# A change to a kernel

A Trainium2 kernel in raw Bass. Each change is traced through the code before it is run; then its result is given, and at the end why.

## The inputs

From the reference program:

~~~python
D_MODEL = 1024
BATCH = 1
SEQ = 1024
DEPTH = 2
DEC_BATCH = 8
DEC_SEQ = 1
PAST_LEN = 256
PAGE_SIZE = 128
MLSTM_HEADS = 4
MLSTM_DV = D_MODEL // 2 // MLSTM_HEADS
MLSTM_DK = MLSTM_DV // 2
MLSTM_CHUNK = 128
FOX_HEADS = 8
FOX_DH = D_MODEL // 2 // FOX_HEADS
Q_BLOCK = 128
RWKV_DH = 64
RWKV_HEADS = D_MODEL // RWKV_DH
RWKV_DECAY_RANK = 64
RWKV_A_RANK = 64
RWKV_G_RANK = 128
FFN_HIDDEN = -(-8 * D_MODEL // (3 * 256)) * 256
EPS = 1e-6
GN_EPS = 64e-5
IN_SIZES = (MLSTM_HEADS * MLSTM_DK, MLSTM_HEADS * MLSTM_DK, MLSTM_HEADS * MLSTM_DV, MLSTM_HEADS * MLSTM_DV,
            MLSTM_HEADS, MLSTM_HEADS, FOX_HEADS * FOX_DH, FOX_HEADS * FOX_DH, FOX_HEADS * FOX_DH, FOX_HEADS)
IN_COLS = sum(IN_SIZES)
MIX_WIDTH = MLSTM_HEADS * MLSTM_DV + FOX_HEADS * FOX_DH
kernel_name = 'mlstm_fox_rwkv7_hybrid_step'
~~~

The reference program's inputs, by name, type and shape:

~~~text
x_prompt: float32 [1, 1024, 1024]
x_sample: float32 [8, 1, 1024]
cache_fox_k: float32 [1, 20, 128, 8, 64]
cache_fox_v: float32 [1, 20, 128, 8, 64]
cache_fox_lf: float32 [1, 20, 128, 8]
state_mlstm_c: float32 [1, 8, 4, 64, 128]
state_mlstm_n: float32 [1, 8, 4, 64]
state_mlstm_m: float32 [1, 8, 4]
state_rwkv_s: float32 [1, 8, 16, 64, 64]
state_rwkv_shift: float32 [1, 8, 1024]
page_table: int32 [8, 2]
norm_g: float32 [2, 4, 1024]
hyb_w_in: float32 [1, 1024, 3088]
mlstm_i_bias: float32 [1, 4]
mlstm_f_bias: float32 [1, 4]
mlstm_out_g: float32 [1, 512]
fox_f_bias: float32 [1, 8]
hyb_w_out: float32 [1, 1024, 1024]
rwkv_mix: float32 [1, 6, 1024]
rwkv_w_r: float32 [1, 1024, 1024]
rwkv_w_k: float32 [1, 1024, 1024]
rwkv_w_v: float32 [1, 1024, 1024]
rwkv_w_o: float32 [1, 1024, 1024]
rwkv_w0: float32 [1, 1024]
rwkv_w1: float32 [1, 1024, 64]
rwkv_w2: float32 [1, 64, 1024]
rwkv_a0: float32 [1, 1024]
rwkv_a1: float32 [1, 1024, 64]
rwkv_a2: float32 [1, 64, 1024]
rwkv_g1: float32 [1, 1024, 128]
rwkv_g2: float32 [1, 128, 1024]
rwkv_k_k: float32 [1, 1024]
rwkv_k_a: float32 [1, 1024]
rwkv_r_k: float32 [1, 16, 64]
rwkv_ln_w: float32 [1, 1024]
rwkv_ln_b: float32 [1, 1024]
ffn_w_gate: float32 [2, 1024, 2816]
ffn_w_up: float32 [2, 1024, 2816]
ffn_w_down: float32 [2, 2816, 1024]
~~~

## The kernel

This version passes the check below. Parts that the changes do not touch are left out, as marked.

~~~python
import math
from contextlib import ExitStack
import numpy as np
import concourse.bass as bass
from concourse import mybir
F32 = mybir.dt.float32
F32R = mybir.dt.float32r
I32 = mybir.dt.int32
ALU = mybir.AluOpType
ACT = mybir.ActivationFunctionType
AX = mybir.AxisListType
P = 128
D = 1024
TP = 1024
NS = 8
T = TP + NS
# ... lines 17 to 31 left out
FH, DH = 8, 64
# ... lines 33 to 38 left out
    def __init__(self, sem, names, before=None):
        self.sem, self.names, self.before = sem, list(names), before or (lambda n: 0)
    def __getitem__(self, name):
        return self.names.index(name) + 1
    def of(self, name, n):
        return n * len(self.names) + self[name] + self.before(n)
    def chain(self, eng, ins, name, n=None):
        ins.then_inc(self.sem, 1)
        eng.wait_ge(self.sem, (self[name] if n is None else self.of(name, n)) + START)
class Order:
    def __init__(self, sem, names, ahead, first, end, items):
        self.sem, self.value, self.done = sem, {}, 0
        for k in range(first, end):
            for name, stage in (x.split(":") for x in names.split()):
                if 0 <= k + ahead[stage] < items:
                    self.value[name, k + ahead[stage]] = len(self.value) + 1
    def of(self, name, n):
        return self.value[name, n] + START
    def turn(self, name, n):
        self.done += 1
        assert self.value[name, n] == self.done, (name, n)
        return 1
def decoder_step(nc, io):
    with ExitStack() as ctx:
# ... lines 63 to 71 left out
        def sem(name):
            sems.append(ctx.enter_context(nc.semaphore(name)))
            return sems[-1]
# ... lines 75 to 80 left out
        ones = sb("ones", [P, P])
        base_xT = take(KT * T * 4)
        xT = nc.alloc_sbuf_tensor_at("xT", [P, KT, T], F32, offset=base_xT)
# ... lines 84 to 94 left out
        def at(region, name, shape, offset, dt=F32):
# ... lines 96 to 116 left out
        sq = at("s", "sq", [P, 2, T], 0)
# ... lines 118 to 122 left out
        PS = ctx.enter_context(nc.psum_tensor("PS", [P, 8, 512], F32))
# ... lines 124 to 689 left out
        def ff_vector(dve, l, norm, n):
# ... lines 691 to 710 left out
            def weight_sum(name, i):
                part = lambda x: ff_part(x, i)
# ... lines 713 to 1221 left out
                dve.wait_ge(EA.sem, EA["rs"] + START)
# ... lines 1223 to 1605 left out
        def fox_tensor(pe):
# ... lines 1607 to 1628 left out
            def turn(j, e, c, n):
                name = turn_name(j, e, c)
                pe.wait_ge(FA.sem, FA[f"E{j}.{e}"] + START)
                ring_free(pe, name)
                for i in range(n):
                    ins = nc.tensor.transpose(PS[:, ring_bank(name), P * i:P * i + P], fx_x[j % 2][:, e, P * (c + i):P * (c + i) + P], ident[:, :])
                ins.then_inc(FT.sem, 1)
# ... lines 1636 to 1648 left out
            def spread(i):
                ring_free(pe, f"R{i}")
                pe.wait_ge(FV.sem, FV[f"inv{4 * i + 3}"] + START)
                for b in range(4):
                    for e in range(2):
                        ins = mm(PS[f_half(e), ring_bank(f"R{i}"), P * b:P * b + P], fx_inv[:, 4 * i + b, e:e + 1].broadcast_to([P, DH]), ident[:, :],
                                 start=True, stop=True)
                ins.then_inc(FT.sem, 1)
# ... lines 1657 to 1908 left out
        RW = {n: i * D for i, n in enumerate("rkvsag")}
# ... lines 1910 to 2229 left out
        NG = 2
        GP = RH // 2 // NG
        GH = 2 * GP
        ITEMS = NT * NG
        W4 = GP * P
        LEVELS = (2, 4, 8, 16)
        half = lambda e: slice(DH * e, DH * e + DH)
# ... lines 2237 to 2241 left out
        def room(name, shape, arena="regions"):
            offset, end = arenas[arena]
            arenas[arena][0] += (4 * int(np.prod(shape[1:])) + 31) // 32 * 32
            assert arenas[arena][0] <= end, (name, arenas[arena][0] - end)
            return nc.alloc_sbuf_tensor_at(name, shape, F32, offset=offset)
        free_at = {}
        f_in = {}
        for n in "rksav":
            free_at[n] = arenas["xT"][0]
            f_in[n] = room(f"f_{n}", [P, 2, GP, P], "xT")
        f_cs, f_iP, f_kk, f_ns, f_b, f_t, f_kp, f_rk = (room(f"f_{n}", [P, GP, P]) for n in "cs iP kk ns b t kp rk".split())
        f_Pe = room("f_Pe", [P, GP, P + 1])
        f_A, f_R = room("f_A", [P, 2, GP, P]), room("f_R", [P, 3, GP, P])
        f_B, f_K = room("f_B", [P, GP, P]), room("f_K", [P, GP, P])
        f_bv, f_g = room("f_bv", [P, 4, GP, P]), room("f_g", [P, 2, GP, P])
        w_rk = room("w_rk", [P, 2 * GP, P])
        t_V, t_B, t_K = (room(f"t_{n}", [P, slots_, W4]) for n, slots_ in (("V", 3), ("B", 2), ("K", 2)))
# ... lines 2259 to 2265 stand in the diff
        q_o = [room(f"q_o{x}", [P, GP, P], a) for x, a in enumerate(("w_hi0", "w_lo1"))]
# ... lines 2267 to 2272 stand in the diff
        z_in = {n: room(f"z_{n}", [P, 8, NS]) for n in "ka"}
        z_ns, z_rk = room("z_ns", [P, 8, NS]), room("z_rk", [P, 8, NS])
        EN = "srvgpkbewl"
        z_all = room("z_all", [P, len(EN), 8, NS], "xT")
# ... lines 2277 to 2279 left out
        VR = DH // VP
        e_t = room("e_t", [HD, VR, DH], "w_hi0")
        e_S = room("e_S", [HD, DH, DH])
# ... lines 2283 to 2288 left out
        QA = Steps(sem("e_act"), "w sq ln rs".split())
        QV = Steps(sem("e_dve"), [f"{x}.{v}" for v in range(VP) for x in "ta sa sw sb s1 vk s2 tr y".split()] + "mu1 mu2 yc yw yb ye yg yt".split())
        s_kept = [buf[half(0), :, :, :].rearrange("v e q k -> v (e q k)") for buf in (q_rhs, q_u)]
        d_bd = {m: nc.alloc_sbuf_tensor_at(f"d_bd{m}", [P, P], F32, offset=free_at["v"] + 2048 + 512 * i) for i, m in enumerate((2, 4, 8, 16))}
        d_lev = {m: nc.alloc_sbuf_tensor_at(f"d_lev{m}", [P, P], F32, offset=free_at["a"] + 512 * i) for i, m in enumerate((1, 2, 4, 8, 16))}
        d_bd[1], d_bd[32], d_bd[64] = ident, m_bd32, m_bd64
        SC = {n: sem(f"sc_{n}") for n in "region s_out z_in s_turned s_copied".split()}
        in_a, in_b, out_st = ([sem(f"sc_{n}{x}") for x in range(2)] for n in ("in_a", "in_b", "out_st"))
# ... lines 2297 to 2315 stand in the diff
            return vecs[:, VEC[name] + GP * g:VEC[name] + GP * g + GP].rearrange("p (q o) -> p q o", o=1).broadcast_to([P, GP, P])
        def per_col(name):
            return vecs[:, VEC[name]:VEC[name] + 8].rearrange("p (k o) -> p k o", o=1).broadcast_to([P, 8, NS])
        def every(mask, n):
            return mask[:, :].rearrange("p (o t) -> p o t", o=1).broadcast_to([P, n, mask.shape[1]])
        def state_rows(state, j):
            return state[0].rearrange("b (kb k4 e) v k -> kb e k4 b (v k)", kb=2, e=2)[j // 2, j % 2]
        def scan_sync(sp):
# ... lines 2324 to 2329 left out
            for k in range(-4, ITEMS + 1):
                n, m, o = k + 4, k + 3, k - 1
                part = lambda name, j: tile(rw[RW[name] + W4 * (j % NG):RW[name] + W4 * (j % NG) + W4, P * (j // NG):P * (j // NG) + P])
                if 0 <= m < ITEMS:
# ... lines 2334 to 2336 left out
                    if m >= 2:
                        sp.wait_ge(BP.sem, BP.of("ptV", m - 2))
                        sp.wait_ge(BV.sem, BV.of("bv", m - 2))
                    sp.dma_start(f_in["v"][:, m % 2, :, :], part("v", m)).then_inc(in_b[m % 2], 16)
                if 0 <= k < ITEMS:
                    if k >= 2:
                        sp.wait_ge(BG.sem, BG.of("o", k - 2))
                    sp.dma_start(f_g[:, k % 2, :, :], part("g", k)).then_inc(in_g[k % 2], 16)
# ... lines 2345 to 2357 left out
                    sp.wait_ge(ZV.sem, ZV["tr"] + START)
# ... lines 2359 to 2373 left out
                if k == ITEMS:
                    sp.wait_ge(out_st[0], 16 * (ITEMS // 2) + START)
                    sp.wait_ge(e_out, 16 * 12 + START)
                    sp.wait_ge(BP.sem, BP.of("pY", ITEMS - 1))
                    mix_early(sp, 1, mix2)
                    for g in range(NG):
                        sp.wait_ge(SC["s_copied"], g + 1 + START)
                        sp.dma_start(io["p_rwkv_s"][0, 0, GH * g:GH * g + GH].rearrange("h v k -> v h k"),
                                     s_kept[g].rearrange("v (h k) -> v h k", k=DH)).then_inc(SC["s_out"], 16)
                if o >= 0:
                    c, g = item(o)
                    sp.wait_ge(BG.sem, BG.of("o", o))
                    sp.dma_start(tile(mix2[W4 * g:W4 * g + W4, P * c:P * c + P]), q_o[o % 2][:, :, :]).then_inc(out_st[o % 2], 16)
            sp.wait_ge(SC["s_out"], 16 * NG + START)
            sp.wait_ge(out_st[1], 16 * (ITEMS // 2) + START)
        def blocks_gpsimd(pool):
            for i in range(NZ):
                pool.wait_ge(z_out[i], 16 * 24 // NZ + START)
            for m in (2, 4, 8, 16, 32, 64):
                view = d_bd[m][:, :].rearrange("p (q i) -> p q i", i=m)
                GM.chain(pool, pool.affine_select(out=view, in_=ones[:, :].rearrange("p (q i) -> p q i", i=m), compare_op=ALU.is_ge, fill=0.0,
                                                  base=0, pattern=[[-m, P // m], [0, m]], channel_multiplier=1), f"bd{m}a")
                GM.chain(pool, pool.affine_select(out=view, in_=view, compare_op=ALU.is_ge, fill=0.0,
                                                  base=m - 1, pattern=[[m, P // m], [0, m]], channel_multiplier=-1), f"bd{m}b")
            GM.chain(pool, pool.affine_select(out=m_strict[:, :], in_=ones[:, :], compare_op=ALU.is_ge, fill=0.0,
                                              base=-1, pattern=[[1, P]], channel_multiplier=-1), "strict")
        def levels_gpsimd(pool):
            tt = nc.gpsimd.tensor_tensor
# ... lines 2402 to 2407 stand in the diff
            kk = vecs[:, VEC["rwkv_k_k"]:VEC["rwkv_k_k"] + 2 * GP]
            GM.chain(pool, tt(c_kk2[:, :], kk, kk, ALU.mult), "kk2")
            GM.chain(pool, tt(w_kk[:, :, :], every(m_bd64, 2 * GP), c_kk2[:, :].rearrange("p (k o) -> p k o", o=1).broadcast_to([P, 2 * GP, P]), ALU.mult), "wkk")
            GM.chain(pool, pool.memset(m_reset[:, :, :], 1.0), "ones")
            GM.chain(pool, pool.memset(m_reset[:, :, 0:1], 0.0), "reset")
        def masks_vector(dve):
            tt, ts = nc.vector.tensor_tensor, nc.vector.tensor_scalar
            dve.wait_ge(GM.sem, GM["reset"] + START)
# ... lines 2416 to 2420 left out
        def scan_gpsimd(pool):
# ... lines 2422 to 2427 left out
            for k in range(-3, ITEMS + 1):
                p, s, i, o = k + 3, k + 2, k + 1, k - 1
                live_p, live_s, live_i, live_o = p < ITEMS, 0 <= s < ITEMS, 0 <= i < ITEMS, 0 <= o
                x = s % 2
                if live_s:
                    pool.wait_ge(BG.sem, BG.of("kp", s))
                    if s:
                        pool.wait_ge(BP.sem, BP.of("pbon", s - 1))
                    tt(f_rk[:, :, :], f_in["r"][:, x, :, :], f_kp[:, :, :], ALU.mult).then_inc(BG.sem, BG.turn("rk", s))
                if live_i:
                    pool.wait_ge(BA.sem, BA.of("rkc", i))
                    tt(g_RK[:, i % 2, :, :], g_RK[:, i % 2, :, :], every(m_incl, GH), ALU.mult).then_inc(BG.sem, BG.turn("rkm", i))
                if live_s:
                    pool.wait_ge(BA.sem, BA.of("pe0", s))
                    if s >= 3:
                        pool.wait_ge(BP.sem, BP.of("pY", s - 3))
                    tt(f_R[:, s % 3, :, :], f_in["r"][:, x, :, :], f_Pe[:, :, 1:P + 1], ALU.mult).then_inc(BG.sem, BG.turn("R", s))
# ... lines 2445 to 2447 left out
                    tt(f_b[:, :, :], f_kk[:, :, :], f_in["a"][:, x, :, :], ALU.mult).then_inc(BG.sem, BG.turn("b", s))
                if k == -1:
                    pool.wait_ge(SC["z_in"], 96 + START)
                    tt(z_kk[:, :, :], z_in["k"][:, :, :], per_col("rwkv_k_k"), ALU.mult).then_inc(ZP.sem, 1)
                    tt(z_rk[:, :, :], z_in["r"][:, :, :], per_col("rwkv_r_k"), ALU.mult).then_inc(ZP.sem, 1)
                if live_i:
# ... lines 2454 to 2463 stand in the diff
                    split_w(pool, 0, plan["out1"][0], KT, sum(plan["out1"]) + 1)
                if live_o:
                    pool.wait_ge(BA.sem, BA.of("ygn", o))
# ... lines 2467 to 2469 left out
                    tt(q_o[o % 2][:, :, :], q_y[:, :, :], f_bv[:, o % 4, :, :], ALU.add).then_inc(BG.sem, BG.turn("sum", o))
                if live_p:
# ... lines 2472 to 2474 left out
                    tt(f_kp[:, :, :], f_in["k"][:, p % 2, :, :], f_t[:, :, :], ALU.mult).then_inc(BG.sem, BG.turn("kp", p))
                if live_o:
                    pool.wait_ge(BG.sem, BG.of("sum", o))
                    pool.wait_ge(in_g[o % 2], in_g_before[o % 2] + 16 * (o // 2 + 1) + START)
                    tt(q_o[o % 2][:, :, :], q_o[o % 2][:, :, :], f_g[:, o % 2, :, :], ALU.mult).then_inc(BG.sem, BG.turn("o", o))
        def scan_tensor(pe):
            mm = nc.tensor.matmul
            def turn(src):
                for q in range(GP):
                    ins = nc.tensor.transpose(PS[:, 4, P * q:P * q + P], src[:, q, :], ident[:, :])
                return ins
# ... lines 2486 to 2491 left out
            def scores(b, left, right):
                for q in range(GP):
                    for e in range(2):
                        ins = mm(PS[:, b + e, P * q:P * q + P], left[half(e), q, :], right[half(e), q, :], start=True, stop=True)
                return ins
            def level_T(C, X):
                for h in range(GH):
                    for r in range(4):
                        ins = mm(PS[quad(r), 2, 32 * h:32 * h + 32], C[quad(r), h, :], X[quad(r), 0, h, :], start=True, stop=True)
                return ins
            def level_X(X):
                for h in range(GH):
# ... lines 2504 to 2509 stand in the diff
                pe.wait_ge(psum_free[u], plan["out1"][u] + START)
            for k in range(-3, ITEMS + 1):
                s, i, n, o = k + 2, k + 1, k, k - 1
                live_s, live_i, live_n, live_o = 0 <= s < ITEMS, 0 <= i < ITEMS, 0 <= n < ITEMS, 0 <= o
                x = n % 2
                S = q_S[:, n % NG, (n // NG) % 2, :, :]
                Xi, Xn = i_X[:, i % 2, :, :, :], i_X[:, n % 2, :, :, :]
# ... lines 2517 to 2525 stand in the diff
                    pe.wait_ge(BV.sem, BV.of("K", i))
                    pe.wait_ge(BA.sem, BA.of("nc", i))
                    pe.wait_ge(BA.sem, BA.of("n", i))
                    scores(0, f_K, f_A[:, i % 2, :, :]).then_inc(BP.sem, BP.turn("pAK", i))
                if live_n:
                    pe.wait_ge(BA.sem, BA.of("w21", n))
                    pe.wait_ge(BG.sem, BG.of("xad", n))
                    for h in range(GH):
                        ins = mm(PS[half(1), 2, DH * h:DH * h + DH], g_N[half(0), x, h, DH:P], i_Xa[half(0), h, :], start=True, stop=True)
                    ins.then_inc(BP.sem, BP.turn("pT64", n))
                if live_i:
                    pe.wait_ge(BG.sem, BG.of("rk", i))
                    pe.wait_ge(BA.sem, BA.of("tB", i))
                    if i == 0:
                        pe.wait_ge(GM.sem, GM["wrk"] + START)
                    if k == 1:
                        pe.wait_ge(ZA.sem, ZA["sq"] + START)
# ... lines 2543 to 2547 left out
                        pe.wait_ge(ZV.sem, ZV["bv"] + START)
                    head_sums(w_rk, f_rk, i % NG).then_inc(BP.sem, BP.turn("pbon", i))
                    pe.wait_ge(BG.sem, BG.of("R", i))
# ... lines 2551 to 2581 stand in the diff
                        pe.wait_ge(BV.sem, BV.of("tr", n))
                    level_X(Xi).then_inc(BP.sem, BP.turn("pX2", i))
                    pe.wait_ge(BV.sem, BV.of("bv", i))
                    turn(f_K).then_inc(BP.sem, BP.turn("ptK", i))
                    pe.wait_ge(BV.sem, BV.of("rb", i))
                    scores(0, f_K, f_R[:, i % 3, :, :]).then_inc(BP.sem, BP.turn("pRK", i))
                if live_s:
                    pe.wait_ge(BA.sem, BA.of("sq", s))
                    if s:
                        pe.wait_ge(BA.sem, BA.of("tK", s - 1))
                    head_sums(w_kk, f_ns, s % NG).then_inc(BP.sem, BP.turn("pkk", s))
                if live_i:
                    pe.wait_ge(BV.sem, BV.of("x2", i))
                    level_T(i_C[:, 2, :, :], Xi).then_inc(BP.sem, BP.turn("pT4", i))
                if live_o:
                    pe.wait_ge(BA.sem, BA.of("y", o))
                    sums(m_cen, q_y, 5).then_inc(BP.sem, BP.turn("pcen", o))
                if live_i:
                    pe.wait_ge(BA.sem, BA.of("t4", i))
                    level_X(Xi).then_inc(BP.sem, BP.turn("pX4", i))
# ... lines 2602 to 2610 stand in the diff
                    level_T(i_C[:, 3, :, :], Xi).then_inc(BP.sem, BP.turn("pT8", i))
                if live_o:
                    pe.wait_ge(BA.sem, BA.of("ysq", o))
                    if live_s:
                        pe.wait_ge(BV.sem, BV.of("ss", s))
                    elif live_i:
                        pe.wait_ge(BA.sem, BA.of("tK", i))
                    sums(m_bd64, q_sq, 4).then_inc(BP.sem, BP.turn("pvar", o))
                if live_i:
                    pe.wait_ge(BA.sem, BA.of("t8", i))
# ... lines 2621 to 2631 stand in the diff
                            col = slice(P * q + DH * e, P * q + DH * e + DH)
                            ins = mm(PS[half(e), 7, DH * q:DH * q + DH], t_B[:, x, col], q_u[:, e, q, :], start=False, stop=True, skip_group_check=True)
                    ins.then_inc(BP.sem, BP.turn("pBU", n))
                if live_s:
                    pe.wait_ge(in_b[s % 2], 16 * (s // 2 + 1) + START)
                    if live_o:
                        pe.wait_ge(BA.sem, BA.of("yln", o))
                    else:
                        pe.wait_ge(BV.sem, BV.of("ss", s))
                    turn(f_in["v"][:, s % 2, :, :]).then_inc(BP.sem, BP.turn("ptV", s))
                if live_i:
                    pe.wait_ge(BV.sem, BV.of("x8", i))
                    level_T(i_C[:, 4, :, :], Xi).then_inc(BP.sem, BP.turn("pT16", i))
                if live_n:
                    pe.wait_ge(BG.sem, BG.of("rkm", n))
# ... lines 2647 to 2652 left out
                if live_i:
                    pe.wait_ge(BA.sem, BA.of("t16", i))
                    level_X(Xi).then_inc(BP.sem, BP.turn("pX16", i))
# ... lines 2656 to 2659 left out
                        pe.wait_ge(BA.sem, BA.of("rkc", s - 1))
                    scores(0, f_B, f_A[:, s % 2, :, :]).then_inc(BP.sem, BP.turn("pN", s))
# ... lines 2662 to 2671 left out
                    ins.then_inc(BP.sem, BP.turn("pT32", i))
                if live_s:
                    pe.wait_ge(BA.sem, BA.of("tV", s))
                    turn(f_B).then_inc(BP.sem, BP.turn("ptB", s))
# ... lines 2676 to 2679 left out
                    ins.then_inc(BP.sem, BP.turn("pY", n))
            pe.wait_ge(BV.sem, BV.of("S", ITEMS - 1))
# ... lines 2682 to 2685 left out
        def scan_scalar(act):
# ... lines 2687 to 2690 left out
            for k in range(-3, ITEMS + 1):
                p, s, i, n, o = k + 3, k + 2, k + 1, k, k - 1
                live_p, live_s, live_i, live_n, live_o = p < ITEMS, 0 <= s < ITEMS, 0 <= i < ITEMS, 0 <= n < ITEMS, 0 <= o
                g, x = s % NG, s % 2
                def keep_T(m):
                    act.wait_ge(BP.sem, BP.of(f"pT{m}", i))
                    nc.scalar.copy(wide(i_T[:, :, :]), PS[:, 2, 0:32 * GH]).then_inc(BA.sem, BA.turn(f"t{m}", i))
                if live_i:
                    act.wait_ge(BP.sem, BP.of("ptV", i))
                    nc.scalar.copy(t_V[:, i % 3, :], PS[:, 4, :]).then_inc(BA.sem, BA.turn("tV", i))
                    act.wait_ge(BP.sem, BP.of("pN", i))
# ... lines 2702 to 2706 left out
                if live_n:
                    act.wait_ge(BP.sem, BP.of("pT32", n))
                    nc.scalar.copy(wide(i_T[:, :, :]), PS[:, 2, 0:32 * GH]).then_inc(BA.sem, BA.turn("t32", n))
                if live_i:
                    nc.scalar.copy(g_N[:, i % 2, :, :], two_banks(0)).then_inc(BA.sem, BA.turn("n", i))
                if live_n:
                    act.wait_ge(BP.sem, BP.of("pX32", n))
                    act.wait_ge(BG.sem, BG.of("diag", n))
                    nc.scalar.copy(i_Xa[quad(1), :, quad(0)], PS[quad(1), 3, 0:32 * GH].rearrange("p (h t) -> p h t", t=32)).then_inc(BA.sem, BA.turn("w21", n))
                if live_i:
                    act.wait_ge(BP.sem, BP.of("ptB", i))
                    nc.scalar.copy(t_B[:, i % 2, :], PS[:, 4, :]).then_inc(BA.sem, BA.turn("tB", i))
                if live_n:
# ... lines 2720 to 2726 stand in the diff
                    if s:
                        act.wait_ge(BG.sem, BG.of("kp", s - 1))
                    for q in range(GP):
                        ins = AC(f_t[:, q, :], f_in["a"][:, x, q, :], ACT.Identity, scale=vec("rwkv_k_a", GP * g + q), bias=c_oka[:, GP * g + q:GP * g + q + 1])
                    ins.then_inc(BA.sem, BA.turn("t", s))
                if live_n:
                    act.wait_ge(BV.sem, BV.of("dm", n))
                    AC(c_D[:, n % 2, :], c_dm[:, :], ACT.Exp, scale=-C0).then_inc(BA.sem, BA.turn("D", n))
# ... lines 2735 to 2747 left out
                if live_s:
                    act.wait_ge(BV.sem, BV.of("cc", s))
                    if s:
                        act.wait_ge(BV.sem, BV.of("A", s - 1))
                        act.wait_ge(BG.sem, BG.of("R", s - 1))
                    AC(f_Pe[:, :, 1:P + 1], f_cs[:, :, :], ACT.Exp, scale=-C0)
                    AC(f_Pe[:, :, 0:1], c_mid[:, s % 4, :].rearrange("p (q o) -> p q o", o=1), ACT.Exp, scale=C0).then_inc(BA.sem, BA.turn("pe0", s))
                if live_i:
                    act.wait_ge(BP.sem, BP.of("ptK", i))
                    nc.scalar.copy(t_K[:, i % 2, :], PS[:, 4, :]).then_inc(BA.sem, BA.turn("tK", i))
                if live_o:
                    act.wait_ge(BP.sem, BP.of("pY", o))
                    if o:
                        act.wait_ge(BG.sem, BG.of("sum", o - 1))
                    nc.scalar.copy(q_y[:, :, :], bank(5)).then_inc(BA.sem, BA.turn("y", o))
# ... lines 2763 to 2768 stand in the diff
                    AC(f_ns[:, :, :], f_ns[:, :, :], ACT.Ln, scale=2.0 ** 20).then_inc(BA.sem, BA.turn("ln", s))
                if live_o:
                    act.wait_ge(BP.sem, BP.of("pcen", o))
                    AC(q_sq[:, :, :], bank(5), ACT.Square).then_inc(BA.sem, BA.turn("ysq", o))
                if live_s:
                    act.wait_ge(BA.sem, BA.of("ln", s))
                    AC(f_ns[:, :, :], f_ns[:, :, :], ACT.Exp, scale=-0.5, bias=SHIFT_C).then_inc(BA.sem, BA.turn("rs", s))
                    if s:
# ... lines 2777 to 2782 stand in the diff
                    act.wait_ge(ZV.sem, ZV["ss"] + START)
                    AC(z_ns[:, :, :], z_ns[:, :, :], ACT.Ln, scale=2.0 ** 20).then_inc(ZA.sem, 1)
                    act.wait_ge(ZA.sem, ZA["ln"] + START)
                    AC(z_ns[:, :, :], z_ns[:, :, :], ACT.Exp, scale=-0.5, bias=SHIFT_C).then_inc(ZA.sem, 1)
                if live_o:
                    act.wait_ge(BP.sem, BP.of("pvar", o))
                    AC(q_rs[:, :, :], bank(4), ACT.Ln, scale=1.0 / DH, bias=GN_C).then_inc(BA.sem, BA.turn("yln", o))
                    act.wait_ge(BA.sem, BA.of("yln", o))
                    AC(q_rs[:, :, :], q_rs[:, :, :], ACT.Exp, scale=-0.5).then_inc(BA.sem, BA.turn("yrs", o))
                if live_p:
# ... lines 2793 to 2795 left out
                    AC(f_ns[:, :, :], f_in["k"][:, p % 2, :, :], ACT.Square).then_inc(BA.sem, BA.turn("sq", p))
                if live_i:
                    keep_T(16)
                if live_o:
# ... lines 2800 to 2803 left out
                    ins.then_inc(BA.sem, BA.turn("ygn", o))
            for g in range(NG):
                act.wait_ge(SC["s_turned"], g + 1 + START)
                nc.scalar.copy(s_kept[g], PS[0:DH, 6 + g, :]).then_inc(SC["s_copied"], 1)
        def sample_update(dve, j):
# ... lines 2809 to 2813 left out
            S, t = e_S[:, rows, :], e_t[:, :, :]
# ... lines 2815 to 2847 left out
            dve.wait_ge(QA.sem, QA["rs"] + START)
# ... lines 2849 to 2853 left out
        def scan_vector(dve):
# ... lines 2855 to 2857 left out
            for k in range(-3, ITEMS + 1):
                s, i, n, o = k + 2, k + 1, k, k - 1
                live_s, live_i, live_n, live_o = 0 <= s < ITEMS, 0 <= i < ITEMS, 0 <= n < ITEMS, 0 <= o
# ... lines 2861 to 2872 left out
                    dve.wait_ge(BA.sem, BA.of("iP", i))
# ... lines 2874 to 2880 left out
                    dve.wait_ge(BP.sem, BP.of("pBU", o))
# ... lines 2882 to 2886 left out
                        dve.wait_ge(BA.sem, BA.of("iP", s - 1))
# ... lines 2888 to 2890 left out
                if live_i:
# ... lines 2892 to 2894 left out
                    dve.wait_ge(BP.sem, BP.of("pAK", i))
# ... lines 2896 to 2899 left out
                    nc.vector.transpose(wide(i_X[:, i % 2, 0, :, :]), wide(i_X[:, i % 2, 1, :, :])).then_inc(BV.sem, BV.turn("xt", i))
                if live_o:
                    dve.wait_ge(BV.sem, BV.of("st", o))
                    dve.wait_ge(BA.sem, BA.of("D", o))
                    tt(new, new, column(c_D[:, o % 2, :]).broadcast_to([P, GP, DH]), ALU.mult).then_inc(BV.sem, BV.turn("S", o))
                if live_s:
                    dve.wait_ge(BV.sem, BV.of("mid", s))
                    tt(f_cs[:, :, :], f_cs[:, :, :], column(c_mid[:, s % 4, :]).broadcast_to([P, GP, P]), ALU.subtract).then_inc(BV.sem, BV.turn("cc", s))
# ... lines 2908 to 2916 left out
                if k == 2:
                    dve.wait_ge(ZA.sem, ZA["rs"] + START)
# ... lines 2919 to 2924 left out
                    tt(z_bv[:, :, :], PS[:, 4, 0:8 * NS].rearrange("p (k t) -> p k t", t=NS), z_in["v"][:, :, :], ALU.mult).then_inc(ZV.sem, 1)
                if k == 4:
                    dve.wait_ge(ZV.sem, ZV["bv"] + START)
# ... lines 2928 to 2934 stand in the diff
                        tt(c_dm[:, :], c_mid[:, n % 4, :], c_mid[:, s % 4, :], ALU.add).then_inc(BV.sem, BV.turn("dm", n))
                    else:
                        nc.vector.tensor_copy(c_dm[:, :], c_mid[:, n % 4, :]).then_inc(BV.sem, BV.turn("dm", n))
                if k == ITEMS - 1:
                    sample_mean(dve)
                if live_i:
                    dve.wait_ge(BP.sem, BP.of("pbon", i))
                    dve.wait_ge(in_b[i % 2], 16 * (i // 2 + 1) + START)
                    if i >= 4:
                        dve.wait_ge(BG.sem, BG.of("sum", i - 4))
                    tt(f_bv[:, i % 4, :, :], bank(4), f_in["v"][:, i % 2, :, :], ALU.mult).then_inc(BV.sem, BV.turn("bv", i))
                    dve.wait_ge(BP.sem, BP.of("pRB", i))
                    tt(g_RB[:, i % 2, :, :], two_banks(0), every(m_incl, GH), ALU.mult).then_inc(BV.sem, BV.turn("rb", i))
                piece(2)
                if live_i:
                    add_X(2, i)
                piece(3)
                if live_i:
                    turn_X(2, i)
                piece(4)
                piece(5)
                if live_s:
# ... lines 2957 to 2964 stand in the diff
                if live_i:
                    turn_X(4, i)
                if live_s:
                    dve.wait_ge(BA.sem, BA.of("rs", s))
                    if s:
                        dve.wait_ge(BG.sem, BG.of("b", s - 1))
                        dve.wait_ge(BV.sem, BV.of("A", s - 1))
                    for q in range(GP):
# ... lines 2973 to 2980 stand in the diff
                    if s:
                        dve.wait_ge(BP.sem, BP.of("pRK", s - 1))
                    tt(f_K[:, :, :], f_kp[:, :, :], f_iP[:, :, :], ALU.mult).then_inc(BV.sem, BV.turn("K", s))
                if live_i:
                    add_X(8, i)
                    turn_X(8, i)
                if live_o:
                    dve.wait_ge(BA.sem, BA.of("yrs", o))
# ... lines 2989 to 2992 left out
                if live_s:
                    dve.wait_ge(BV.sem, BV.of("kkn", s))
                    dve.wait_ge(BA.sem, BA.of("pe0", s))
                    stt(f_A[:, x, :, :], f_kk[:, :, :], -1.0, f_Pe[:, :, 0:P], ALU.mult, ALU.mult).then_inc(BV.sem, BV.turn("A", s))
# ... lines 2997 to 3183 left out
~~~

## The check

Each version is built for the chip and then run in the instruction-level simulator with its race detector on. The run must end, and the outputs must be finite and agree with the reference within bounds. A version can fail by a data race, a semaphore race, a deadlock, NaN or inf, wrong values, a read of memory that it has not written, or a refusal by the build. The simulator fills memory that was never written with NaN and refuses most reads of bytes that still belong to an earlier tile.

## Change 1, to the kernel above

~~~diff
--- before.py
+++ after.py
@@ -2259,7 +2259,7 @@
         g_N, g_AK, g_RB, g_RK = (room(f"g_{n}", [P, 2, GH, P]) for n in ("N", "AK", "RB", "RK"))
         i_nc, i_C = room("i_nc", [P, GH, 32]), room("i_C", [P, 5, GH, 32])
         i_X, i_T = room("i_X", [P, 2, 2, GH, 32]), room("i_T", [P, GH, 32])
-        i_XT, i_Xa, i_T64 = room("i_XT", [P, GH, P]), room("i_Xa", [P, GH, DH]), room("i_T64", [P, GH, DH])
+        i_XD, i_X21, i_Xa, i_T64 = (room(f"i_{n}", [P, GH, DH]) for n in ("XD", "X21", "Xa", "T64"))
         q_rhs, q_u = room("q_rhs", [P, 2, GP, DH]), room("q_u", [P, 2, GP, DH])
         q_S = room("q_S", [P, NG, 2, GP, DH])
         q_y, q_sq, q_rs = (room(f"q_{n}", [P, GP, P], a) for n, a in (("y", "w_hi1"), ("sq", "w_hi1"), ("rs", "w_lo1")))
@@ -2267,6 +2267,7 @@
         m_reset = room("m_reset", [P, GP, P], "xT")
         m_strict, m_incl, m_bd64, m_cen, m_bd32 = (room(f"m_{n}", [P, P], "xT") for n in ("strict", "incl", "bd64", "cen", "bd32"))
         m_lev, m_ic = room("m_lev", [P, 5, 32], "xT"), room("m_ic", [P, 32], "xT")
+        m_pair = room("m_pair", [P, DH], "xT")
         c_mid, c_dm, c_D = room("c_mid", [P, 4, GP]), room("c_dm", [P, GP]), room("c_D", [P, 2, GP])
         c_oka, c_kk2 = room("c_oka", [P, 8], "xT"), room("c_kk2", [P, 8], "xT")
         w_kk = room("w_kk", [P, 2 * GP, P], "xT")
@@ -2297,19 +2298,20 @@
         in_g, in_g_before = (bias_in, gate_w_in), (48, 32)
         AHEAD = {"p": 3, "s": 2, "i": 1, "n": 0, "o": -1}
         BG = Order(sem("sc_pool"), "rk:s rkm:i R:s b:s xad:i diag:i sum:o kp:p o:o", AHEAD, -3, ITEMS + 1, ITEMS)
-        BA = Order(sem("sc_act"), "tV:i nc:i t32:n n:i w21:n tB:i t64:n x21:n t:s D:n t2:i pe0:s tK:i y:o rkc:i t4:i ln:s ysq:o rs:s iP:s t8:i yln:o yrs:o sq:p t16:i ygn:o", AHEAD, -3, ITEMS + 1, ITEMS)
+        BA = Order(sem("sc_act"), "tV:i nc:i t32:n n:i w21:n tB:i t64:n x21:n t:s D:n t2:i pe0:s tK:i y:o rkc:i rhs7:n t4:i ln:s ysq:o rs:s iP:s u7:n t8:i yln:o yrs:o sq:p t16:i ygn:o", AHEAD, -3, ITEMS + 1, ITEMS)
         BV = Order(sem("sc_dve"), "B:i xs16:n x16:n st:o cs:s mid:s ct:i ak:i xi:i xt:i S:o cc:s tr:n dm:n bv:i rb:i xs2:i x2:i ss:s rhs:n xs4:i x4:i kkn:s u:n K:s xs8:i x8:i yn:o A:s", AHEAD, -3, ITEMS + 1, ITEMS)
-        BP = Order(sem("sc_pe"), "pX32:n pAK:i pT64:n pbon:i pRB:i pX64:n pT2:i pAS:n pX2:i ptK:i pRK:i pkk:s pT4:i pcen:o pX4:i pU:n pT8:i pvar:o pX8:i pBU:n ptV:s pT16:i pX16:i pN:s pT32:i ptB:s pY:n", AHEAD, -3, ITEMS + 1, ITEMS)
+        BP = Order(sem("sc_pe"), "pX32:n pAK:i pT64:n pbon:i pRB:i pX64:n pAS:n pT2:i pX2:i ptK:i pRK:i pkk:s pT4:i pcen:o pX4:i pU:n pT8:i pvar:o pX8:i pBU:n ptV:s pT16:i pX16:i pN:s pT32:i ptB:s pY:n", AHEAD, -3, ITEMS + 1, ITEMS)
         ZP = Steps(sem("z_pool"), "kk rk".split())
         ZA = Steps(sem("z_act"), "sq ln rs".split())
         ZT = Steps(sem("z_pe"), "ss bon".split())
         ZV = Steps(sem("z_dve"), "lnw lnb k1 kp ss kkn b rk bv tr".split())
         GM = Steps(sem("b_masks"), [f"bd{m}{x}" for m in (2, 4, 8, 16, 32, 64) for x in "ab"] + ["strict"] + [f"{x}{m}" for m in (1, 2, 4, 8, 16) for x in ("lev", "up")]
-                   + "incl cen kk2 wkk ones reset wrk S".split())
+                   + "pair incl cen kk2 wkk ones reset wrk S".split())
         VM = Steps(sem("b_ic_done"), "i0 l0 l1 l2 l3 l4 cen oka".split())
         quad = lambda i: slice(32 * i, 32 * i + 32)
         item = lambda n: (n // NG, n % NG)
         wide = lambda ap: ap.rearrange("p q t -> p (q t)")
+        flat = lambda buf: buf[:, :, :, :].rearrange("p e q v -> p (e q v)")
         bank = lambda b: PS[:, b, :].rearrange("p (q t) -> p q t", q=GP)
         two_banks = lambda b: PS[:, b:b + 2, :].rearrange("p b (q t) -> p (b q) t", q=GP)
         def per_pair(name, g):
@@ -2402,6 +2404,7 @@
             for m in (1, 2, 4, 8, 16):
                 GM.chain(pool, tt(d_lev[m][:, :], d_bd[2 * m][:, :], d_bd[m][:, :], ALU.subtract), f"lev{m}")
                 GM.chain(pool, tt(d_lev[m][:, :], d_lev[m][:, :], m_strict[:, :], ALU.mult), f"up{m}")
+            GM.chain(pool, tt(m_pair[:, :], m_bd32[:, 0:DH], m_bd32[:, DH:P], ALU.add), "pair")
             GM.chain(pool, pool.affine_select(out=m_incl[:, :], in_=ones[:, :], compare_op=ALU.is_ge, fill=0.0,
                                               base=0, pattern=[[1, P]], channel_multiplier=-1), "incl")
             GM.chain(pool, nc.gpsimd.tensor_scalar(m_cen[:, :], m_bd64[:, :], -1.0 / DH, None, ALU.mult), "cen")
@@ -2454,10 +2457,10 @@
                     pool.wait_ge(BV.sem, BV.of("x16", i))
                     if i:
                         pool.wait_ge(BP.sem, BP.of("pU", i - 1))
-                    spread = lambda w, blocks: i_X[:, i % 2, w, :, :].rearrange("p h (r t) -> p h r t", r=1).broadcast_to([P, GH, blocks, 32])
-                    on_diagonal = lambda blocks: m_bd32[:, 0:32 * blocks].rearrange("p (h r t) -> p h r t", h=1, r=blocks).broadcast_to([P, GH, blocks, 32])
-                    tt(i_Xa[:, :, :].rearrange("p h (r t) -> p h r t", t=32), spread(0, 2), on_diagonal(2), ALU.mult).then_inc(BG.sem, BG.turn("xad", i))
-                    tt(i_XT[:, :, :].rearrange("p h (r t) -> p h r t", t=32), spread(1, 4), on_diagonal(4), ALU.mult).then_inc(BG.sem, BG.turn("diag", i))
+                    spread = lambda w: i_X[:, i % 2, w, :, :].rearrange("p h (r t) -> p h r t", r=1).broadcast_to([P, GH, 2, 32])
+                    in_pairs = m_pair[:, :].rearrange("p (h r t) -> p h r t", h=1, r=2).broadcast_to([P, GH, 2, 32])
+                    tt(i_Xa[:, :, :].rearrange("p h (r t) -> p h r t", t=32), spread(0), in_pairs, ALU.mult).then_inc(BG.sem, BG.turn("xad", i))
+                    tt(i_XD[:, :, :].rearrange("p h (r t) -> p h r t", t=32), spread(1), in_pairs, ALU.mult).then_inc(BG.sem, BG.turn("diag", i))
                 if o == ITEMS - 1:
                     pool.wait_ge(e_out, 16 * 12 + START)
                     pool.wait_ge(out_st[0], 16 * (ITEMS // 2) + START)
@@ -2504,6 +2507,7 @@
                     for r in range(4):
                         ins = mm(PS[quad(r), 3, 32 * h:32 * h + 32], X[quad(r), 1, h, :], i_T[quad(r), h, :], start=True, stop=True)
                 return ins
+            nothing = m_incl[half(1), 0:DH]
             pe.wait_ge(VM.sem, len(VM.names) + START)
             pe.wait_ge(GM.sem, GM["reset"] + START)
             for u in range(2):
@@ -2517,9 +2521,8 @@
                 if live_n:
                     pe.wait_ge(BA.sem, BA.of("t32", n))
                     for h in range(GH):
-                        for b in (0, 2):
-                            mm(PS[quad(b), 3, 32 * (GH + h):32 * (GH + h) + 32], i_T[quad(b + 1), h, :], Xn[quad(b + 1), 1, h, :], start=True, stop=True)
-                    for h in range(GH):
+                        mm(PS[quad(0), 3, 32 * (GH + h):32 * (GH + h) + 32], i_T[quad(1), h, :], Xn[quad(1), 1, h, :], start=True, stop=True)
+                        mm(PS[quad(2), 3, 32 * (GH + h):32 * (GH + h) + 32], i_T[quad(3), h, :], Xn[quad(3), 1, h, :], start=True, stop=True)
                         ins = mm(PS[quad(1), 3, 32 * h:32 * h + 32], Xn[quad(1), 1, h, :], i_T[quad(1), h, :], start=True, stop=True)
                     ins.then_inc(BP.sem, BP.turn("pX32", n))
                 if live_i:
@@ -2551,31 +2554,32 @@
                     pe.wait_ge(BV.sem, BV.of("ak", i))
                     scores(0, f_B, f_R[:, i % 3, :, :]).then_inc(BP.sem, BP.turn("pRB", i))
                 if live_n:
-                    pe.wait_ge(BA.sem, BA.of("t64", n))
-                    pe.wait_ge(BA.sem, BA.of("x21", n))
-                    pe.wait_ge(BG.sem, BG.of("diag", n))
-                    for h in range(GH):
-                        ins = mm(PS[half(0), 3, DH * h:DH * h + DH], i_T64[half(1), h, :], i_XT[half(1), h, DH:P], start=True, stop=True)
-                    ins.then_inc(BP.sem, BP.turn("pX64", n))
-                if live_i:
-                    pe.wait_ge(BV.sem, BV.of("xt", i))
-                    level_T(i_C[:, 1, :, :], Xi).then_inc(BP.sem, BP.turn("pT2", i))
-                if live_n:
                     pe.wait_ge(BV.sem, BV.of("ak", n))
                     pe.wait_ge(BA.sem, BA.of("tV", n))
                     if n == 0:
                         pe.wait_ge(GM.sem, GM["S"] + START)
                     if n:
                         pe.wait_ge(BV.sem, BV.of("S", n - 1))
+                    pe.wait_ge(BA.sem, BA.of("t64", n))
+                    pe.wait_ge(BA.sem, BA.of("x21", n))
+                    pe.wait_ge(BG.sem, BG.of("diag", n))
+                    part = lambda h, a, b: PS[half(b), 6 + a, DH * h:DH * h + DH]
+                    AK = lambda h, a, b: g_AK[half(a), x, h, half(b)]
+                    V = lambda h, a: t_V[half(a), n % 3, P * (h % GP) + DH * (h // GP):P * (h % GP) + DH * (h // GP) + DH]
+                    mm(PS[half(0), 7, 0:GP * DH], nothing, S[half(1), :, :].rearrange("p q v -> p (q v)"), start=True, stop=False, skip_group_check=True)
+                    for h in range(GH):
+                        mm(part(h, 0, 0), AK(h, 0, 0), V(h, 0), start=(h == 0), stop=False, skip_group_check=True)
+                        mm(part(h, 1, 1), AK(h, 1, 1), V(h, 1), start=(h == 0), stop=False, skip_group_check=True)
+                        mm(part(h, 0, 1), AK(h, 0, 1), V(h, 0), start=(h == 0), stop=False, skip_group_check=True)
+                        ins = mm(PS[half(0), 3, DH * h:DH * h + DH], i_T64[half(1), h, :], i_XD[half(1), h, :], start=True, stop=True)
+                    ins.then_inc(BP.sem, BP.turn("pX64", n))
                     for q in range(GP):
-                        for e in range(2):
-                            mm(PS[:, 6 + e, DH * q:DH * q + DH], g_AK[:, x, GP * e + q, :], t_V[:, n % 3, P * q + DH * e:P * q + DH * e + DH],
-                               start=(q == 0), stop=False, skip_group_check=True)
-                    for q in range(GP):
-                        for e in range(2):
-                            ins = mm(PS[:, 6 + e, DH * q:DH * q + DH], f_A[half(e), x, q, :], S[half(e), q, :],
-                                     start=False, stop=True, skip_group_check=True)
+                        for e, b in ((0, 0), (1, 1), (0, 1), (1, 0)):
+                            ins = mm(part(GP * e + q, e, b), f_A[half(e), x, q, half(b)], S[half(e), q, :], start=False, stop=True, skip_group_check=True)
                     ins.then_inc(BP.sem, BP.turn("pAS", n))
+                if live_i:
+                    pe.wait_ge(BV.sem, BV.of("xt", i))
+                    level_T(i_C[:, 1, :, :], Xi).then_inc(BP.sem, BP.turn("pT2", i))
                 if live_i:
                     pe.wait_ge(BA.sem, BA.of("t2", i))
                     if live_n:
@@ -2602,9 +2606,13 @@
                 if live_n:
                     pe.wait_ge(BV.sem, BV.of("rhs", n))
                     pe.wait_ge(BV.sem, BV.of("tr", n))
-                    for e in range(2):
-                        for q in range(GP):
-                            ins = mm(PS[:, 6, DH * (GP * e + q):DH * (GP * e + q) + DH], i_XT[:, GP * e + q, :], q_rhs[:, e, q, :], start=True, stop=True)
+                    U = lambda h, a, b: PS[half(b), 6 + a, DH * h:DH * h + DH]
+                    rhs = lambda h, a: q_rhs[half(a), h // GP, h % GP, :]
+                    mm(PS[half(0), 7, :], nothing, q_rhs[half(1), :, :, :].rearrange("p e q v -> p (e q v)"), start=True, stop=True, skip_group_check=True)
+                    for h in range(GH):
+                        mm(U(h, 0, 0), i_XD[half(0), h, :], rhs(h, 0), start=(h == 0), stop=True, skip_group_check=True)
+                        mm(U(h, 1, 1), i_XD[half(1), h, :], rhs(h, 1), start=(h == 0), stop=True, skip_group_check=True)
+                        ins = mm(U(h, 0, 1), i_X21[half(0), h, :], rhs(h, 0), start=(h == 0), stop=True, skip_group_check=True)
                     ins.then_inc(BP.sem, BP.turn("pU", n))
                 if live_i:
                     pe.wait_ge(BV.sem, BV.of("x4", i))
@@ -2621,11 +2629,11 @@
                     level_X(Xi).then_inc(BP.sem, BP.turn("pX8", i))
                 if live_n:
                     pe.wait_ge(BA.sem, BA.of("tK", n))
+                    pe.wait_ge(BV.sem, BV.of("u", n))
                     for q in range(GP):
                         for e in range(2):
                             col = slice(P * q + DH * e, P * q + DH * e + DH)
                             mm(PS[half(e), 7, DH * q:DH * q + DH], t_K[:, x, col], t_V[:, n % 3, col], start=(q == 0), stop=False, skip_group_check=True)
-                    pe.wait_ge(BV.sem, BV.of("u", n))
                     pe.wait_ge(BA.sem, BA.of("tB", n))
                     for q in range(GP):
                         for e in range(2):
@@ -2720,7 +2728,7 @@
                     act.wait_ge(BP.sem, BP.of("pT64", n))
                     nc.scalar.copy(wide(i_T64[half(1), :, :]), PS[half(1), 2, :]).then_inc(BA.sem, BA.turn("t64", n))
                     for b in (0, 2):
-                        ins = nc.scalar.copy(i_XT[quad(b), :, quad(b + 1)], PS[quad(b), 3, 32 * GH:64 * GH].rearrange("p (h t) -> p h t", t=32))
+                        ins = nc.scalar.copy(i_XD[quad(b), :, quad(1)], PS[quad(b), 3, 32 * GH:64 * GH].rearrange("p (h t) -> p h t", t=32))
                     ins.then_inc(BA.sem, BA.turn("x21", n))
                 if live_s:
                     act.wait_ge(in_a[x], 64 * (s // 2 + 1) + START)
@@ -2763,6 +2771,12 @@
                 if live_i:
                     act.wait_ge(BP.sem, BP.of("pRK", i))
                     nc.scalar.copy(g_RK[:, i % 2, :, :], two_banks(0)).then_inc(BA.sem, BA.turn("rkc", i))
+                if live_n:
+                    act.wait_ge(BP.sem, BP.of("pAS", n))
+                    if n:
+                        act.wait_ge(BP.sem, BP.of("pU", n - 1))
+                    nc.scalar.copy(flat(q_rhs), PS[:, 7, :]).then_inc(BA.sem, BA.turn("rhs7", n))
+                if live_i:
                     keep_T(4)
                 if live_s:
                     act.wait_ge(BV.sem, BV.of("ss", s))
@@ -2777,6 +2791,11 @@
                         act.wait_ge(BV.sem, BV.of("B", s - 1))
                         act.wait_ge(BV.sem, BV.of("K", s - 1))
                     AC(f_iP[:, :, :], f_cs[:, :, :], ACT.Exp, scale=C0).then_inc(BA.sem, BA.turn("iP", s))
+                if live_n:
+                    act.wait_ge(BP.sem, BP.of("pU", n))
+                    if n:
+                        act.wait_ge(BP.sem, BP.of("pY", n - 1))
+                    nc.scalar.copy(flat(q_u), PS[:, 7, :]).then_inc(BA.sem, BA.turn("u7", n))
                 if live_i:
                     keep_T(8)
                 if k == 1:
@@ -2928,7 +2947,7 @@
                     nc.vector.transpose(e_tr[:, :, :, :].rearrange("p n c r -> p (n c r)"), z_all[:, :, :, :].rearrange("p n k t -> p (n k t)")).then_inc(ZV.sem, 1)
                 if live_n:
                     dve.wait_ge(BP.sem, BP.of("pX64", n))
-                    nc.vector.tensor_copy(i_XT[half(0), :, DH:P], PS[half(0), 3, :].rearrange("p (h t) -> p h t", t=DH)).then_inc(BV.sem, BV.turn("tr", n))
+                    nc.vector.tensor_copy(i_X21[half(0), :, :], PS[half(0), 3, :].rearrange("p (h t) -> p h t", t=DH)).then_inc(BV.sem, BV.turn("tr", n))
                     if n:
                         dve.wait_ge(BA.sem, BA.of("D", n - 1))
                     if live_s:
@@ -2957,8 +2976,8 @@
                     dve.wait_ge(BP.sem, BP.of("pkk", s))
                     ts(f_ns[:, :, :], bank(4), 1e-24, None, ALU.max).then_inc(BV.sem, BV.turn("ss", s))
                 if live_n:
-                    dve.wait_ge(BP.sem, BP.of("pAS", n))
-                    nc.vector.tensor_copy(q_rhs[:, :, :, :].rearrange("p e q v -> p e (q v)"), PS[:, 6:8, 0:DH * GP]).then_inc(BV.sem, BV.turn("rhs", n))
+                    dve.wait_ge(BA.sem, BA.of("rhs7", n))
+                    tt(flat(q_rhs), PS[:, 6, :], flat(q_rhs), ALU.add).then_inc(BV.sem, BV.turn("rhs", n))
                 if live_i:
                     add_X(4, i)
                 piece(6)
@@ -2973,8 +2992,8 @@
                         ins = stt(f_kk[:, q, :], f_in["k"][:, x, q, :], vec("rwkv_k_k", GP * g + q), f_ns[:, q, :], ALU.mult, ALU.mult)
                     ins.then_inc(BV.sem, BV.turn("kkn", s))
                 if live_n:
-                    dve.wait_ge(BP.sem, BP.of("pU", n))
-                    nc.vector.tensor_copy(q_u[:, :, :, :].rearrange("p e q v -> p (e q v)"), PS[:, 6, :]).then_inc(BV.sem, BV.turn("u", n))
+                    dve.wait_ge(BA.sem, BA.of("u7", n))
+                    tt(flat(q_u), PS[:, 6, :], flat(q_u), ALU.add).then_inc(BV.sem, BV.turn("u", n))
                 if live_s:
                     dve.wait_ge(BG.sem, BG.of("kp", s))
                     dve.wait_ge(BA.sem, BA.of("iP", s))
~~~

### Trace

1. Hunks in order.
- Buffers: `i_XT` becomes `i_XD` and `i_X21`, each [P, 8, 64]; `m_pair` [P, 64] joins arena xT.
- Orders: `BA` gains `rhs7:n` and `u7:n`; `BP` moves `pAS:n` ahead of `pT2:i`; `GM` gains `pair`; `flat` is new.
- Pool: `m_pair` is built; `xad` and `diag` use it.
- PE: `nothing`; pX32 loops merged; pX64 and pAS interleaved over banks 3, 6, 7; pU split over banks 6, 7; the `u` wait in pBU moves up.
- ACT: x21 writes `i_XD`; bank 7 is copied to `q_rhs` (`rhs7`) and to `q_u` (`u7`).
- DVE: tr writes `i_X21`; `rhs` and `u` become adds of bank 6 and the ACT copy.

2. Space. GP=4, GH=8, P=128. `i_XT` was 8·128·4 = 4096 B; `i_XD`+`i_X21` are 2048+2048, so "regions" is unchanged. If arena xT spans the xT tensor, it is 8·1032·4 = 33024 B. The printed rooms there are: f_in 5·4096 = 20480; `m_reset` 2048 → 22528; five masks 2560 → 25088; `m_lev`, `m_ic` 768 → 25856; `m_pair` 256 → 26112; `c_oka`, `c_kk2` 64 → 26176; `w_kk` 4096 → 30272; `z_all` 2560 → 32832. That leaves 192 B. The arena's definition and a few room lines are left out, so this is the printed total only.

3. Do the turns match the orders? BP: the code increments pRB, pX64, pAS, then pT2, as the string says. BA: rkc (i), rhs7 (n), `keep_T(4)`; later iP (s), u7 (n), `keep_T(8)`. Both agree with the string. GM: "pair" follows up16 and precedes incl in both places. Every turn assertion is met for k=-3, where only p and smaller stages are live, through k=16, where only o is live.

4. Masks. `m_bd32` is one on its own 32-block, so adding columns 0:64 to 64:128 gives quadrant r ones at local columns 32·(r%2). `GM.chain` waits after bd32b, and the sum is chained too, so Pool reads finished bytes. `diag` then writes all of `i_XD`. x21 writes `i_XD[quad(b), :, quad(1)]` for b=0,2: old columns quad(1) and quad(3), local 32:64 in both. Does x21 follow diag? ACT already waited `BG.of("diag", n)` before w21. The copied `i_Xa` now has blocks on partitions 64-127 as well, but pT64 reads `i_Xa[half(0)...]` only.

5. pAS values. `nothing = m_incl[half(1), 0:DH]`: m_incl keeps t-p ≥ 0; with p≥64 and t<64 it is all zero, and `GM["reset"]` comes after incl. Its product zeroes bank 7, half(0), columns 0:256. The moving operand S is finite at n=0 through `GM["S"]`, waited just above.
AK(h,0,0) → bank 6 half(0); AK(h,0,1) → bank 6 half(1); AK(h,1,1) → bank 7 half(1); all 512 columns. The dropped (1,0) block is the masked lower one if `ak` keeps the causal mask; its line is left out.
State terms: e=0 goes to bank 6 columns 0:256, e=1 to bank 7 columns 256:512. For e=1, b=0 the destination columns 256:512 of bank 7 half(0) were not written by `nothing`; its start cleared the bits over the whole bank and those quadrants, so start=False overwrites. The PSUM page of the Trainium skill states that zero region. Every column of both banks is therefore defined, and bank 6 + bank 7 equals the old sum in the same head order (DH·(GP·e+q)).

6. Does a later start wipe a group? Starts at h==0 hit bank 6 half(0), bank 7 half(1), bank 6 half(1), each before any other write to that bank × quadrants except `nothing`, which is alone in bank 7 half(0). No partial sum is lost. Some columns never receive stop=True; the same skill page says the last flag has no observable effect, and the matmuls carry `skip_group_check=True`.

7. Row tiles. Unordered TensorE writes from two row tiles of one tiling mode must not meet in one bank × quadrant. Bank 6 takes only rows half(0), bank 7 only half(1), in pAS and pU. The interleaved pX64 takes rows half(1) into bank 3. pX32 keeps the same row-to-quadrant pairs. pBU writes bank 7 with all rows, now after the `u` wait, which follows u7 and so pU's completion. The next pAS waits `S` of n-1, after `st`, after pBU. These are ordered.

8. pU. `nothing` times `q_rhs[half(1)]` flat is [64]×[512] into bank 7 half(0): one bank, exactly 512. U(h,0,0), U(h,1,1) use `i_XD`; U(h,0,1) uses `i_X21[half(0)]`. The old product had the same nonzero blocks. `tr` is waited; x21 and diag were waited at pX64.

9. Overwrites. `rhs7` writes `q_rhs`: the last reader, pU n-1, is waited. `u7` writes `q_u`: its readers pBU and pY of n-1 are covered by `pY` n-1, later on PE. Is `i_X21` overwritten while pU n-1 reads it? tr n waits pX64 n, a higher count on the same in-order matmul stream. Pool's diag waits `pU` i-1. `i_Xa` is protected by the same wait.

10. Removed DVE waits on pAS and pU. DVE now waits rhs7 and u7, which ACT starts only after pAS and pU, so bank 6 reads are ordered through ACT. A's rewrite of `f_A[:, x]` for s=n+2 still follows rhs n on DVE, and hence pAS n. Bank 7: ACT's rhs7 ends before DVE's rhs, and PE's pU waits rhs; ACT's u7 ends before DVE's u, and pBU waits u. Bank 3: tr is waited before pX2.
Each add takes one PSUM input and one SBUF input, with SBUF output over the same addresses; the limit of one PSUM tensor is kept.

11. Could the new ACT waits close a cycle? Take k=5 (n=5, i=6, s=7). pAS needs S4, t64, x21, ak, tV: all precede rhs7 in their queues. ACT's D needs dm, after tr, after pX64, which needs none of D5. rhs7 then frees DVE rhs, which needs ss7 from pkk, before pU. PE needs t4 before pU; ACT's t4 comes right after rhs7 and needs pT4, whose x2 precedes rhs on DVE. Before u7, ACT does ln, ysq, rs, iP; these need ss7, pcen and B, K of item 6, all earlier than pU or u. DVE's u needs kkn, hence rs, before u7. pT8 needs x4, before u. No edge points backward. At k=0 (n=0) the `if n` waits vanish; at k=15 the s and i stages drop and only n, o terms remain.

12. Tail. `s_kept` reuses `q_rhs` and `q_u`; ACT waits s_turned, which PE reaches after pY 15 and its `S` wait.

13. Weighing: no fault follows from the printed lines. The riskiest access is bank 7 half(0), shared by a zero product and accumulating state terms and read by ACT; it is closed by the `nothing` matmul with start=True and by `act.wait_ge(BP.sem, BP.of("pAS", n))`. The tight xT arena is the residual doubt. The version should pass.

Verdict before the run: it passes the check (chance of passing: 83 in 100).

### Result

The version passed the check. It also gave the right result on a Trainium2 chip.

## Why change 1 passed

A near version was refused by the build:

~~~text
AssertionError: tensor_tensor: in0 and in1 cannot both be in PSUM; an instruction reads at most one non-scalar input from PSUM (copy one to SBUF first)
  line 3188, in kernel: decoder_step(nc, io)
  line 3139, in decoder_step: @block.vector
  line 3156, in _: scan_vector(dve)
  line 2968, in scan_vector: tt(q_rhs[:, :, :, :].rearrange("p e q v -> p (e q v)"), PS[:, 6, :], PS[:, 7, :], ALU.add).then_inc(BV.sem, BV.turn("rhs", n))
~~~

From that version to this one:

~~~diff
--- before.py
+++ after.py
@@ -2299,5 +2299,5 @@
         AHEAD = {"p": 3, "s": 2, "i": 1, "n": 0, "o": -1}
         BG = Order(sem("sc_pool"), "rk:s rkm:i R:s b:s xad:i diag:i sum:o kp:p o:o", AHEAD, -3, ITEMS + 1, ITEMS)
-        BA = Order(sem("sc_act"), "tV:i nc:i t32:n n:i w21:n tB:i t64:n x21:n t:s D:n t2:i pe0:s tK:i y:o rkc:i t4:i ln:s ysq:o rs:s iP:s t8:i yln:o yrs:o sq:p t16:i ygn:o", AHEAD, -3, ITEMS + 1, ITEMS)
+        BA = Order(sem("sc_act"), "tV:i nc:i t32:n n:i w21:n tB:i t64:n x21:n t:s D:n t2:i pe0:s tK:i y:o rkc:i rhs7:n t4:i ln:s ysq:o rs:s iP:s u7:n t8:i yln:o yrs:o sq:p t16:i ygn:o", AHEAD, -3, ITEMS + 1, ITEMS)
         BV = Order(sem("sc_dve"), "B:i xs16:n x16:n st:o cs:s mid:s ct:i ak:i xi:i xt:i S:o cc:s tr:n dm:n bv:i rb:i xs2:i x2:i ss:s rhs:n xs4:i x4:i kkn:s u:n K:s xs8:i x8:i yn:o A:s", AHEAD, -3, ITEMS + 1, ITEMS)
         BP = Order(sem("sc_pe"), "pX32:n pAK:i pT64:n pbon:i pRB:i pX64:n pAS:n pT2:i pX2:i ptK:i pRK:i pkk:s pT4:i pcen:o pX4:i pU:n pT8:i pvar:o pX8:i pBU:n ptV:s pT16:i pX16:i pN:s pT32:i ptB:s pY:n", AHEAD, -3, ITEMS + 1, ITEMS)
@@ -2312,4 +2312,5 @@
         item = lambda n: (n // NG, n % NG)
         wide = lambda ap: ap.rearrange("p q t -> p (q t)")
+        flat = lambda buf: buf[:, :, :, :].rearrange("p e q v -> p (e q v)")
         bank = lambda b: PS[:, b, :].rearrange("p (q t) -> p q t", q=GP)
         two_banks = lambda b: PS[:, b:b + 2, :].rearrange("p b (q t) -> p (b q) t", q=GP)
@@ -2771,4 +2772,10 @@
                     act.wait_ge(BP.sem, BP.of("pRK", i))
                     nc.scalar.copy(g_RK[:, i % 2, :, :], two_banks(0)).then_inc(BA.sem, BA.turn("rkc", i))
+                if live_n:
+                    act.wait_ge(BP.sem, BP.of("pAS", n))
+                    if n:
+                        act.wait_ge(BP.sem, BP.of("pU", n - 1))
+                    nc.scalar.copy(flat(q_rhs), PS[:, 7, :]).then_inc(BA.sem, BA.turn("rhs7", n))
+                if live_i:
                     keep_T(4)
                 if live_s:
@@ -2785,4 +2792,9 @@
                         act.wait_ge(BV.sem, BV.of("K", s - 1))
                     AC(f_iP[:, :, :], f_cs[:, :, :], ACT.Exp, scale=C0).then_inc(BA.sem, BA.turn("iP", s))
+                if live_n:
+                    act.wait_ge(BP.sem, BP.of("pU", n))
+                    if n:
+                        act.wait_ge(BP.sem, BP.of("pY", n - 1))
+                    nc.scalar.copy(flat(q_u), PS[:, 7, :]).then_inc(BA.sem, BA.turn("u7", n))
                 if live_i:
                     keep_T(8)
@@ -2965,6 +2977,6 @@
                     ts(f_ns[:, :, :], bank(4), 1e-24, None, ALU.max).then_inc(BV.sem, BV.turn("ss", s))
                 if live_n:
-                    dve.wait_ge(BP.sem, BP.of("pAS", n))
-                    tt(q_rhs[:, :, :, :].rearrange("p e q v -> p (e q v)"), PS[:, 6, :], PS[:, 7, :], ALU.add).then_inc(BV.sem, BV.turn("rhs", n))
+                    dve.wait_ge(BA.sem, BA.of("rhs7", n))
+                    tt(flat(q_rhs), PS[:, 6, :], flat(q_rhs), ALU.add).then_inc(BV.sem, BV.turn("rhs", n))
                 if live_i:
                     add_X(4, i)
@@ -2981,6 +2993,6 @@
                     ins.then_inc(BV.sem, BV.turn("kkn", s))
                 if live_n:
-                    dve.wait_ge(BP.sem, BP.of("pU", n))
-                    tt(q_u[:, :, :, :].rearrange("p e q v -> p (e q v)"), PS[:, 6, :], PS[:, 7, :], ALU.add).then_inc(BV.sem, BV.turn("u", n))
+                    dve.wait_ge(BA.sem, BA.of("u7", n))
+                    tt(flat(q_u), PS[:, 6, :], flat(q_u), ALU.add).then_inc(BV.sem, BV.turn("u", n))
                 if live_s:
                     dve.wait_ge(BG.sem, BG.of("kp", s))
~~~

The two new DVE sums are the likeliest place to break. Each product is now split by contraction half over banks 6 and 7, so both halves must be added. Written directly from `PS[:, 6, :]` and `PS[:, 7, :]`, each sum has two PSUM tensor inputs.

The near version wrote the `rhs` sum that way and was refused: "in0 and in1 cannot both be in PSUM". Its `u` sum has the same form, though the build stopped at the first. The PSUM page of the Trainium skill agrees: a VectorE instruction takes at most one PSUM tensor, and a second would read as zeros without an error.

Here ACT first copies bank 7 with `nc.scalar.copy(flat(q_rhs), PS[:, 7, :])`, and DVE runs `tt(flat(q_rhs), PS[:, 6, :], flat(q_rhs), ALU.add)`; `q_u` is handled alike. The waits on `rhs7` and `u7` order copy before add. `BP.of("pU", n - 1)` and `BP.of("pY", n - 1)` order each copy after the previous item's reads.

The sum also needs defined bytes everywhere. In pAS the zero `nothing` matmul with `start=True` clears the bits of bank 7, half(0), and writes zeros to columns 0:256, so the later state terms with `start=False` overwrite columns 256:512. In pU it writes zeros to all 512 columns there.

The trace in hindsight. The forecast was right. Step 10 decided it: "Each add takes one PSUM input and one SBUF input". Steps 5 to 7 closed the other real risk, the accumulation starts and row tiles in banks 6 and 7.

One aside in step 3 is wrong: at k=-3 only p is live (s is -1), not "p and smaller stages"; its conclusion on the turns stands. The recount of step 2 agrees: 32832 of 33024 B, 192 B left.

Step 2 rested on an unseen arena definition and room lines, step 5 on the unseen `ak` mask for the dropped (1,0) block, and steps 9 and 12 on unseen pY operands and the unseen s_turned lines. The passing result settles the space doubt and bears out the dropped block.

To carry over. When a matmul result is split over two PSUM banks and summed on VectorE, check that each add takes only one tensor input from PSUM, and that the copy of the other bank is ordered after the last readers of its SBUF buffer and before the add.
